# A change to a kernel

A Trainium2 kernel in Tile for eight cores. Each change is traced through the code before it is run; then its result is given, and at the end why.

## The inputs

From the reference program:

~~~python
D_MODEL = 2048
BATCH = 1
SEQ = 256
DEPTH = 1
GRID_W = 64
CTX_LEN = 256
N_HEADS_ATTN = 16
HEAD_DIM = 64
D_ATTN = N_HEADS_ATTN * HEAD_DIM
D_MIX = D_MODEL
D_CONV = D_MIX - D_ATTN
N_CONV_GROUPS = 16
CONV_WIDTH = 3
WIN_H = 8
WIN_W = 16
ROW_BLOCK = 2
D_FF = 5632
ROPE_BASE = 10000.0
EPS = 1e-6
N_MOD = 9
SPLITS = (D_ATTN, 2 * D_ATTN, 3 * D_ATTN, 3 * D_ATTN + D_CONV, 3 * D_ATTN + 2 * D_CONV)
D_IN = 3 * D_ATTN + 3 * D_CONV
kernel_name = "hybrid_na_shortconv_macaron_dit_layer"
_drawn_inputs = setup_float32
def setup_float32(seed: int = 0) -> dict:
    key = jax.random.key(0)
    ks = jax.random.split(key, 24)
    f32 = jnp.float32
    L, D = DEPTH, D_MODEL
    def nrm(k, shape, s):
        return jax.random.normal(k, shape, f32) * s
    def gain(k, shape):
        return 1.0 + 0.05 * jax.random.normal(k, shape, f32)
    return {
        "x": nrm(ks[0], (BATCH, SEQ, D), 1.0),
        "c": nrm(ks[1], (BATCH, D), 1.0),
        "ctx": nrm(ks[2], (BATCH, CTX_LEN, D), 1.0),
        "c_ctx": nrm(ks[3], (D,), 1.0),
        "w_ada": nrm(ks[4], (L, D, N_MOD * D), 0.5 * D ** -0.5),
        "b_ada": nrm(ks[5], (L, N_MOD * D), 0.02),
        "ff1_norm": gain(ks[6], (L, D)),
        "ff1_w_in": nrm(ks[7], (L, D, 2 * D_FF), D ** -0.5),
        "ff1_w_out": nrm(ks[8], (L, D_FF, D), D_FF ** -0.5),
        "mix_norm": gain(ks[9], (L, D)),
        "w_in": nrm(ks[10], (L, D, D_IN), D ** -0.5),
        "q_norm": gain(ks[11], (L, HEAD_DIM)),
        "k_norm": gain(ks[12], (L, HEAD_DIM)),
        "rpb": nrm(ks[13], (L, N_HEADS_ATTN, 2 * WIN_H - 1, 2 * WIN_W - 1), 0.1),
        "conv_w": nrm(ks[14], (L, CONV_WIDTH, D_CONV), CONV_WIDTH ** -0.5),
        "conv_b": nrm(ks[15], (L, D_CONV), 0.02),
        "out_norm_attn": gain(ks[16], (L, D_ATTN)),
        "out_norm_conv": gain(ks[17], (L, D_CONV)),
        "w_out": nrm(ks[18], (L, D_MIX, D), D_MIX ** -0.5),
        "ff2_norm": gain(ks[19], (L, D)),
        "ff2_w_in": nrm(ks[20], (L, D, 2 * D_FF), D ** -0.5),
        "ff2_w_out": nrm(ks[21], (L, D_FF, D), D_FF ** -0.5),
    }
def setup_float32(seed=0):
    import zlib
    import numpy as np
    out = dict(_drawn_inputs(seed))
    spreads = {}
    factors = {'ff1_norm': 7.116,
     'mix_norm': 2.911,
     'q_norm': 8.0,
     'k_norm': 8.0,
     'rpb': 40.716,
     'conv_b': 64.0,
     'out_norm_attn': 25.79,
     'out_norm_conv': 25.75,
     'ff2_norm': 8.0}
    for name, (base, spread) in spreads.items():
        noise = np.random.default_rng([zlib.crc32(name.encode()), seed]).standard_normal(out[name].shape)
        drawn = base * np.exp(spread * noise) if base else spread * noise
        out[name] = __import__('jax').numpy.asarray(drawn.astype(out[name].dtype))
    for name, factor in factors.items():
        out[name] = (out[name] * factor).astype(out[name].dtype)
    return out
def setup_inputs():
    return {k: jnp.asarray(v).astype(jnp.bfloat16) for k, v in setup_float32(0).items()}
~~~

## The kernel

This version passes the check below. Parts that the changes do not touch are left out, as marked.

~~~python
import numpy as np
import ml_dtypes
import concourse.bass as bass
import concourse.tile as tile
from concourse import mybir
BF = mybir.dt.bfloat16
F32 = mybir.dt.float32
F16 = mybir.dt.float16
HS = 2.0 ** -6
ALU = mybir.AluOpType
ACT = mybir.ActivationFunctionType
AX = mybir.AxisListType
GROUPS = [list(range(8))]
D = 2048
EPS = 1e-6
_ALL = ("core_a", "core_b", "hbm")
def input_shard_spec():
    return {
        "ff1_norm": (None, _ALL),
        "mix_norm": (None, _ALL),
        "ff2_norm": (None, _ALL),
        "rpb": (None, _ALL, None, None),
        "conv_w": (None, None, _ALL),
        "conv_b": (None, _ALL),
        "out_norm_attn": (None, _ALL),
        "out_norm_conv": (None, _ALL),
        "ff1_w_out": (None, _ALL, None),
    }
def _tables():
# ... lines 30 to 35 left out
    rope = np.stack([np.tile(cs.T, (2, 1)), np.tile(sn.T, (2, 1))], 1).astype(np.float32)
# ... lines 37 to 41 left out
    mask = np.tile(m, (2, 4))[::-1]
# ... lines 43 to 49 left out
def kernel(tc, ins, outs):
# ... lines 51 to 55 left out
    SYNC = mybir.DependencyInfo(mybir.DependencyClass.Sync, mybir.DependencyReason.DATA)
    ET = mybir.EngineType
# ... lines 58 to 63 left out
    ):
        def T(shape, dt=F32, name=None, tag=None, pool=ap, **kw):
            return pool.tile(shape, dt, name=name, tag=tag or name, **kw)
        nbank = [0]
        rot = list(range(8))
        def PS(shape, dt=F32, bank=None):
            b = rot[nbank[0] % len(rot)] if bank is None else bank
            nbank[0] += bank is None
            return pp.tile(shape, dt, name=f"bank{b}", tag=f"bank{b}")
        hist = []
        DEPTH = [4]
        def bulk(out, in_, depth=None, after=None):
            depth = depth or DEPTH[0]
            i = nc.sync.dma_start(out=out, in_=in_)
            if len(hist) >= depth:
                tc.add_manual_dep(i.ins, hist[-depth].ins.name, SYNC, reason="throttle")
            if after is not None:
                tc.add_manual_dep(i.ins, after.ins.name, SYNC, reason="throttle")
            hist.append(i)
            return i
# ... lines 84 to 102 left out
        ADA_SLOT = {1: "wq0", 0: "wq1", 4: "wm0", 3: "wm1", 2: "wm2", 5: "ada", 7: ("ffin9", "ffin11", "ffin13", "ffin15"), 6: ("ffin8", "ffin10", "ffin12", "ffin14"), 8: "ada"}
        def load_ada(j, after=None):
            if isinstance(ADA_SLOT[j], tuple):
                ada_sb[j] = [wp.tile([128, 4, 256], BF, name=f"ada{j}_{q}", tag=t) for q, t in enumerate(ADA_SLOT[j])]
                for q, t in enumerate(ada_sb[j]):
                    bulk(t[:], wada[:, q * 4:(q + 1) * 4, bass.ds(pid * 256 + j * 2048, 256)])
                return
            t = wp.tile([128, 16, 256], BF, name=f"ada{j}", tag=ADA_SLOT[j])
            for hf in range(2):
                bulk(t[:, hf * 8:(hf + 1) * 8, :], wada[:, hf * 8:(hf + 1) * 8, bass.ds(pid * 256 + j * 2048, 256)], after=after)
                after = None
            ada_sb[j] = t
# ... lines 115 to 118 left out
        def load_brow(j, tag):
            brow[j] = T([1, 256], BF, f"brow{j}", tag=tag)
            return nc.sync.dma_start(out=brow[j][:], in_=ins["b_ada"][:, bass.ds(pid * 256 + j * 2048, 256)])
# ... lines 122 to 126 left out
        eyf = T([128, 128], F32, "eyf", pool=cp)
        w1v = ins["ff1_w_in"][0].rearrange("(k p) (s c) -> p k s c", p=128, s=2)
        w2v = ins["ff2_w_in"][0].rearrange("(k p) (s c) -> p k s c", p=128, s=2)
        def load_ffin(v, nm, ks, ts, after=None):
            for k in ks:
                t = wp.tile([128, 2, 704], BF, name=f"{nm}{k}", tag=f"ffin{k}")
                bulk(t[:], v[:, k, :, bass.ds(pid * 704, 704)], after=after)
                after = None
                ts[k] = t
        w1 = {}
        load_ffin(w1v, "w1_", range(3), w1)
        w1o = [wp.tile([128, 2, 2048], BF, name=f"w1o{i}", tag=f"wq{i}") for i in (2,)]
# ... lines 139 to 149 left out
        def ars(dst, src, scale, nm):
            nc.scalar.activation(dst, src, ACT.Abs_reciprocal_sqrt, bias=eps[nm][:], scale=scale)
# ... lines 152 to 171 left out
        def norm_a(i, t, nm):
            ss = T([128, 1], F32, f"{nm}ss{i}")
            junk = T([128, 2048], BF, f"junk{nm}{i}", tag="snd0")
            nc.scalar.activation(junk[:], t[:], ACT.Square, accum_out=ss[:])
            rs = T([128, 1], F32, f"{nm}rs{i}")
            if nm == "x":
                ars(rs[:], ss[:], 1.0 / D, "o")
            else:
                rsqrt(rs[:], ss[:], 1.0 / D, EPS, [128, 1], f"{nm}{i}")
            nc.vector.tensor_scalar(t[:].bitcast(F16), t[:], rs[:], None, ALU.mult)
        def norm_b(xT, i, t):
            t16 = t[:].bitcast(F16)
            for g in range(2):
                ps = PS([128, 8, 128], F16)
                for k in range(8):
                    kk = g * 8 + k
                    nc.tensor.transpose(ps[:, k, :], t16[:, kk * 128:(kk + 1) * 128], ident16[:])
                (nc.vector.tensor_copy if g else nc.scalar.copy)((xT[g][:, :, i * 128:(i + 1) * 128] if isinstance(xT, list) else xT[:, g * 8:(g + 1) * 8, i * 128:(i + 1) * 128]), ps[:])
# ... lines 190 to 205 left out
        def ada_mm(j, bank=None, hs=(0, 1), ps=None):
            ps = PS([128, 2, 2], F32, bank) if ps is None else ps
            for h in hs:
                for k in range(16):
                    nc.tensor.matmul(ps[:, h, :], lhsT=ada_sb[j][:, k, h * 128:(h + 1) * 128], rhs=csv[:, k, :], start=(k == 0), stop=(k == 15))
            return ps
        class AdaVec:
            def __init__(self, j, tags, nv=1):
                self.j, self.k, self.n = j, 0, nv
                self.acc = [T([128, 256], F32, f"acc{a}{j}", tag=tags[a]) for a in range(2)]
                self.out = [T([128, 256], F16, f"accx{a}") for a in range(2)]
            def step(self, n):
                for i in range(self.k, self.k + n):
                    k, v, a = (i, 0, i % 2) if self.n == 1 else (i // 2, i % 2, i % 2)
                    w = ada_sb[self.j]
                    w = w[k // 4][:, k % 4, :] if isinstance(w, list) else w[:, k, :]
                    c = csf[:, k, v:v + 1]
                    dst = self.out[a] if i >= 16 * self.n - 2 else self.acc[a]
                    if i < 2:
                        nc.vector.tensor_scalar(dst[:], w, c, None, ALU.mult)
                    else:
                        nc.vector.scalar_tensor_tensor(dst[:], w, c, self.acc[a][:], ALU.mult, ALU.add)
                self.k += n
            def cols(self, bank=None, ps=None):
                ps = PS([128, 2, 2], F32, bank) if ps is None else ps
                sets = [self.out] if self.n == 1 else [[o] for o in self.out]
                c = 3 - len(sets)
                for h in range(2):
                    for v, outs in enumerate(sets):
                        for a, o in enumerate(outs):
                            nc.tensor.matmul(ps[:, h, v:v + c], lhsT=o[:, h * 128:(h + 1) * 128], rhs=ones[:, 0:c], start=(a == 0), stop=(a == len(outs) - 1))
                return ps
            def row(self, *a, **kw):
                return sum_row(self.j, [o[:] for o in self.out], *a, **kw)
        def sum_row(j, outs, name, dt, mul, tag=None, bank=None):
            ps = PS([128, 256], F32, bank)
            for a, o in enumerate(outs):
                nc.tensor.matmul(ps[:], lhsT=ones[:], rhs=o, start=(a == 0), stop=False)
            nc.tensor.matmul(ps[:], lhsT=ones[0:1, :], rhs=brow[j][:], start=False, stop=True)
            o = T([128, 256], dt, name, tag=tag)
            nc.scalar.activation(o[:], ps[:], ACT.Copy, scale=mul)
            return o
        class AdaProd(AdaVec):
            def __init__(self, j, tags, nv=1, pool=ap, outs=("tb1", "rbc")):
                self.j, self.k, self.n, self.sums = j, 0, nv, []
                self.m = 32 // len(tags) // 2
                self.pr = [T([128, self.m, 256], F16, f"pr{j}{a}", tag=t, pool=pool) for a, t in enumerate(tags)]
                self.out = [T([128, 256], F16, f"accy{a}", tag=outs[a]) for a in range(nv)]
            def step(self, n):
                for i in range(self.k, self.k + n):
                    (v, k), m = divmod(i, 16), self.m
                    w = ada_sb[self.j]
                    w = w[k // 4][:, k % 4, :] if isinstance(w, list) else w[:, k, :]
                    nc.scalar.activation(self.pr[k // m][:, k % m, :], w, ACT.Copy, scale=csf[:, k, v:v + 1])
                    if k % m == m - 1:
                        self.sums += [(v, k // m, h) for h in (4, 2, 1) if 2 * h <= m] + ([(v, k // m, 0)] if k >= m else [])
                self.k += n
            def add(self, n=1):
                for _ in range(min(n, len(self.sums))):
                    v, q, h = self.sums.pop(0)
                    p, o = self.pr[q], self.out[v]
                    if h == 0:
                        nc.vector.tensor_tensor(o[:], o[:], p[:, 0, :], ALU.add)
                    elif h == 1:
                        nc.vector.tensor_tensor(p[:, 0, :] if q else o[:], p[:, 0, :], p[:, 1, :], ALU.add)
                    else:
                        nc.vector.tensor_tensor(p[:, 0:h, :], p[:, 0:h, :], p[:, h:2 * h, :], ALU.add)
        def bias2(j, b=None):
            src = (pt[:, 12:30] if b is None else b[:]).rearrange("p (c j) -> p j c", c=2)[:, j]
            return src.unsqueeze(2).to_broadcast([128, 2, 2])
        def ada_scale(j, grow, dst, mul=1.0, bank=None, ps=None):
            ps = ada_mm(j, bank) if ps is None else ps
            t = T([128, 2, 2], F32, f"adat{j}")
            nc.vector.tensor_tensor(t[:], ps if isinstance(ps, bass.AP) else ps[:], bias2(j, pb1), ALU.add)
            g = pt[:, grow:grow + 2].unsqueeze(2).to_broadcast([128, 2, 2])
            if mul != 1.0:
                nc.vector.scalar_tensor_tensor(dst, t[:], float(mul), g, ALU.mult, ALU.mult)
            else:
                nc.vector.tensor_tensor(dst, t[:], g, ALU.mult)
        def ada_shift(j, dst, bank=None):
            ps = ada_mm(j, bank)
            return nc.vector.tensor_tensor(dst, ps[:], bias2(j), ALU.add)
        def ada_gate(j, dst, mul):
            ps = ada_mm(j)
            nc.vector.tensor_tensor(dst, ps[:], bias2(j), ALU.add)
            if mul != 1.0:
                nc.vector.tensor_scalar(dst, dst, mul, None, ALU.mult)
        def ag(out, in_, pat, stream=None, extra=()):
            pairs = [(out, in_, pat)] + list(extra)
            with tc.collective(replica_groups=GROUPS, shared_outs=[o for o, _, _ in pairs], sems=1, stream=stream) as cc:
                (recv,) = cc.sems
                n = 0
                for o, i, p in pairs:
                    n += cc.remote_dma_broadcast_einops(o, i, remote_sem=recv, repeat=p, sizes={"a": 4, "p": 16} if "(a p)" in p else None)
                cc.wait_inc(recv, n, acquire=[o for o, _, _ in pairs])
        def ag2(out, in_, out2, in2, mid=None):
            with tc.collective(replica_groups=GROUPS, shared_outs=[out, out2], sems=2) as cc:
                r0, r1 = cc.sems
                n0 = cc.remote_dma_broadcast_einops(out, in_, remote_sem=r0, repeat="R p f -> S p R f")
                if mid:
                    mid()
                n1 = cc.remote_dma_broadcast_einops(out2, in2, remote_sem=r1, repeat="R p f -> S p R f")
                cc.wait_inc(r0, n0, acquire=[out])
                cc.wait_inc(r1, n1, acquire=[out2])
        def a2a(out, in_, stream=None):
            with tc.collective(replica_groups=GROUPS, shared_outs=[out], sems=1, stream=stream) as cc:
                (recv,) = cc.sems
                n = cc.remote_dma_broadcast_einops(out, in_, remote_sem=recv, rearrange="R p S f -> S p R f")
                cc.wait_inc(recv, n, acquire=[out])
        def keep_warm(n, src=None, bank=None):
            ps = PS([128, 512], F32, bank)
            for _ in range(n):
                nc.tensor.matmul(ps[:], lhsT=ident, rhs=xt[0][:, 0:512].bitcast(F16) if src is None else src, start=True, stop=True)
# ... lines 319 to 326 left out
        def modulate_k(dst, src, mods, k, v):
            g, b = mods[:, k // 2, k % 2, v:v + 1], mods[:, k // 2, k % 2, 2 + v:3 + v]
            if k % 2:
                return nc.scalar.activation(dst, src, ACT.Identity, bias=b, scale=g)
            return nc.vector.tensor_scalar(dst, src, g, b, ALU.mult, ALU.add)
        def lhs_in(w, k, f):
            c = f * 128 if f < 5 else (768 + (f - 5) * 128 if f < 10 else 640)
            return w[k][:].rearrange("p s c -> p (s c)")[:, c:c + 128]
# ... lines 335 to 339 left out
        def silu_to(src, n, nm, p=128):
            t = T([128, n], F32, nm, tag={"s5x": "s50", "s5c": "s51"}.get(nm, nm))
            nc.scalar.activation(t[:p], src, ACT.Silu)
            return t
        def swiglu(dst, s, lo, hi):
            nc.vector.scalar_tensor_tensor(dst[0:64], lo, HS, s[0:64], ALU.mult, ALU.mult)
            if hi is not None:
                nc.vector.scalar_tensor_tensor(dst[64:128], hi, HS, s[64:128], ALU.mult, ALU.mult)
# ... lines 348 to 360 left out
        tc.add_manual_dep(i.ins, hist[-1].ins.name, SYNC, reason="throttle")
# ... lines 362 to 382 left out
        w1o = [wp.tile([128, 2, 2048], BF, name=f"w1o{i}", tag=f"wq{i}") for i in range(2)] + w1o
# ... lines 384 to 386 left out
        wo = wp.tile([128, 16, 256], BF, name="wo", tag="wo")
        wov = ins["w_out"][0].rearrange("(k p) c -> p k c", p=128)
        wmix = [wp.tile([128, 16, 2, 128], BF, name=f"wmix{i}", tag=f"wm{i}") for i in range(3)]
# ... lines 390 to 393 left out
        def load_mix(i, pieces=range(8), after=None):
            for p in pieces:
                k, s = p % 4 * 4, p // 4
                bulk(wmix[i][:, k:k + 4, s, :], wmv[:, k:k + 4, 2 * i + s, bass.ds(pid * 128, 128)], after=after)
                after = None
# ... lines 399 to 428 left out
            def __init__(self, w, h, n, nm):
                self.w, self.h, self.n, self.nm = w, h, n, nm
                ps = PS([128, n], F32)
                for k in range(16):
                    nc.tensor.matmul(ps[:], lhsT=lhs_in(w, k, 10), rhs=h(k), start=(k == 0), stop=(k == 15))
                self.prev = ps[64:128, :]
                self.s5 = silu_to(ps[0:64, :], n, f"s5{nm}", 64)
            def pair(self, i, dst, dst5):
                n = self.n
                ps = PS([128, 2, n], F32)
                for s in range(2):
                    for k in range(16):
                        nc.tensor.matmul(ps[:, s, :], lhsT=lhs_in(self.w, k, 5 * s + i), rhs=self.h(k), start=(k == 0), stop=(k == 15))
                s = silu_to(ps[:, 0, :], n, f"sil{i % 2}")
                swiglu(dst, s, self.prev, ps[0:64, 1, :])
                self.prev = ps[64:128, 1, :]
                if i == 4:
                    swiglu(dst5, self.s5, self.prev, None)
# ... lines 447 to 461 left out
        def mods_done():
            nc.vector.tensor_scalar(gate1[:], a2.cols()[:], 0.5 / HS, None, ALU.mult)
            nc.vector.scalar_tensor_tensor(gate1[:], bias2(2), 0.5 / HS, gate1[:], ALU.mult, ALU.add)
            nc.vector.tensor_tensor(s2[:], a3.cols()[:], bias2(3), ALU.add)
            shx.shift(s2[:, :, 0])
            shc.shift(s2[:, :, 1])
# ... lines 468 to 478 left out
        EV, OD = range(0, 16, 2), (range(1, 12, 2), range(13, 16, 2))
        class FF2In:
            def __init__(self, w, h, n, nm):
                self.w, self.h, self.n, self.nm = w, h, n, nm
                self.ps0 = PS([128, n + 1], F32)
            def first(self, ks):
                for k in ks:
                    nc.tensor.matmul(self.ps0[:], lhsT=lhs_in(self.w, k, 10), rhs=self.h(k)[:, 0:self.n + 1], start=(k == 0), stop=(k == 15), skip_group_check=True)
            def begin(self, rb):
                n, self.rb, ps = self.n, rb, self.ps0
                bi = T([128, 1], F32, f"ffb5{self.nm}")
                nc.scalar.copy(bi[:], ps[:, n:n + 1])
                t = T([128, n], F32, f"fft5{self.nm}", tag="cgs")
                nc.vector.tensor_tensor(t[:], ps[:, 0:n], rb, ALU.mult)
                self.prev = (t[64:128], bi[64:128])
                self.s5 = T([128, n], F32, f"s5{self.nm}", tag=f"s5{self.nm[-1]}")
                nc.scalar.activation(self.s5[0:64], t[0:64], ACT.Silu, bias=bi[0:64], scale=1.0)
            def pair(self, i, ks, ps=None):
                n = self.n
                ps = PS([128, 2, n + 1], F32) if ps is None else ps
                for s in range(2):
                    for k in ks:
                        nc.tensor.matmul(ps[:, s, :], lhsT=lhs_in(self.w, k, 5 * s + i), rhs=self.h(k)[:, 0:n + 1], start=(k == 0 and s == 0), stop=(k == 15), skip_group_check=True)
                return ps
# ... lines 503 to 515 left out
        def shard_T(src, nm):
            o = T([128, 2, 256], F32, nm)
            ps = PS([128, 2, 256], BF)
            for h in range(2):
                for t in range(2):
                    nc.tensor.transpose(ps[:, h, t * 128:(t + 1) * 128], src[:, t, h * 128:(h + 1) * 128], ident)
            nc.scalar.copy(o[:], ps[:])
            return o
        perm16 = T([128, 128], F16, "perm16", pool=cp)
        nc.vector.tensor_copy(perm16[:], cbf[:, 384:512])
        qg = T([128, 2], F32, "qg")
# ... lines 527 to 530 left out
        cgb = T([128, 2], F32, "cgb")
        nc.vector.tensor_scalar(cgb[:, 0:1], pt[:, 7:8], 1.0 / HS, None, ALU.mult)
        nc.vector.tensor_tensor(cgb[:, 1:2], pt[:, 7:8], pt[:, 11:12], ALU.mult)
        ars(warm[:], ones[:, 0:1], 1.0, "o")
# ... lines 535 to 540 left out
        def ff1_out_part(hid, half, snd, Ss):
            for S in Ss:
                d = S * 2 + half
                ps = PS([128, 256], F32)
                for k in range(6):
                    nc.tensor.matmul(ps[:], lhsT=w1o[k // 2][:, k % 2, d * 128:(d + 1) * 128], rhs=hid[:, k, :], start=(k == 0), stop=(k == 5))
                i = (nc.vector.tensor_copy if S % 2 else nc.scalar.copy)(snd[:, S, :], ps[:])
            return i
        def resid(dst, rcv, base, gate, fill=()):
            fill = list(fill) + [lambda: None] * 3
            nc.vector.tensor_tensor(rcv[:, 0:4, :], rcv[:, 0:4, :], rcv[:, 4:8, :], ALU.add)
            fill[0]()
            nc.vector.tensor_tensor(rcv[:, 0:2, :], rcv[:, 0:2, :], rcv[:, 2:4, :], ALU.add)
            fill[1]()
            nc.vector.tensor_tensor(rcv[:, 0, :], rcv[:, 0, :], rcv[:, 1, :], ALU.add)
            nc.vector.scalar_tensor_tensor(dst, rcv[:, 0, :], gate, base, ALU.mult, ALU.add)
        def stats_col(dst, srcs, n, bank=None, copy=None):
            m = n // 128
            ps = PS([128, m], F32, bank)
            for t in range(m):
                for i, q in enumerate(srcs):
                    nc.tensor.matmul(ps[:, t:t + 1], lhsT=q[:, t * 128:(t + 1) * 128], rhs=ones[:, 0:1], start=(i == 0), stop=(i == len(srcs) - 1))
            return (copy or nc.vector.tensor_copy)(dst, ps[:])
        def rstd_cols(r8, m, nm):
            r = T([128, m], F32, f"rc{nm}")
            nc.vector.tensor_reduce(r[:], r8.rearrange("p r m -> p m r"), AX.X, ALU.add)
            rsqrt(r[:], r[:], HS * HS / D, HS * HS * EPS, [128, m], f"c{nm}")
            return r
        def diags(r, m, first=0):
            dg = [T([128, 128], F32, f"dg{first + j}") for j in range(m)]
            for j in range(m):
                nc.vector.tensor_scalar(dg[j][:], eyf[:], r[:, j:j + 1], None, ALU.mult)
            return dg
        def bcast_diags(dst, dg, bank=None):
            ps = PS([128, len(dg), 128], F32, bank)
            for j, d in enumerate(dg):
                nc.tensor.matmul(ps[:, j, :], lhsT=onesf[:], rhs=d[:], start=True, stop=True)
            nc.scalar.copy(dst, ps[:])
        def bcast_cols(dst, r, m, nm):
            bcast_diags(dst, diags(r, m))
        FT = {"x": "xnT", "f0": "tok0", "f1": "tok1"}
        class Share:
            def __init__(self, n, nm):
                self.n, self.nm, self.m = n, nm, n // 128
                self.xb = T([128, 2, n + 2], F16, f"xb{nm}")
                self.sq = T([128, 2, n], BF, f"sq{nm}", tag="hsqq" if nm == "f1" else "sq")
                if nm == "c":
                    self.hf = [T([128, 8, n + 2], F16, f"full{nm}{h}", tag=("cnTa", "cnTb")[h]) for h in range(2)]
                    self.h = lambda k: self.hf[k % 2][:, k // 2, :]
                else:
                    self.full = T([128, 8, 2, n + 2], F16, f"full{nm}", tag=FT[nm])
                    self.h = lambda k: self.full[:, k // 2, k % 2, :]
                self.bufs()
            def shift(self, sh):
                nc.vector.tensor_copy(self.xb[:, :, self.n:self.n + 2], sh.unsqueeze(2).to_broadcast([128, 2, 2]))
            def half(self, h, x1, gm):
                i = nc.vector.tensor_scalar(self.xb[:, h, 0:self.n], x1, gm, None, ALU.mult)
                nc.scalar.activation(self.sq[:, h, :], x1, ACT.Square)
                return i
            def bufs(self):
                self.r8 = T([128, 8, self.m], F32, f"r8{self.nm}")
                self.col = T([128, self.m], F32, f"col{self.nm}")
            def stats(self, copy=None, bank=None):
                return stats_col(self.col[:], [self.sq[:, 0, :], self.sq[:, 1, :]], self.n, bank, copy=copy)
            def ap(self, h=None):
                if h is None:
                    return self.full[:].rearrange("p r h f -> p r (h f)"), self.xb[:].rearrange("p h f -> p (h f)")
                return self.hf[h][:], self.xb[:, h, :]
            def rstd(self):
                return rstd_cols(self.r8[:], self.m, self.nm)
        for qt in range(2):
            nc.vector.tensor_tensor(bias[:, qt], bias[:, qt], mask.unsqueeze(1).to_broadcast([128, 2, 256]), ALU.add)
        GA = "R p f -> S p R f"
        A2 = "R p S f -> S p R f"
        x1 = xTs
        x1c = cTs
        shx = Share(256, "x")
        shc = Share(256, "c")
        rx = [T([128, 8, 256], F16, f"rcvx{h}", tag=f"rcv{h}") for h in range(2)]
        rc = [T([128, 8, 256], F16, f"rcvc{h}", tag=f"tok{h}") for h in range(2)]
        cx = tc.collective(replica_groups=GROUPS, sems=9,
                           shared_outs=[t[:] for t in rx + rc] + [shx.full[:], shx.r8[:], shc.hf[0][:], shc.hf[1][:], shc.r8[:]])
        cc = cx.__enter__()
        sm = cc.sems
        LO, HI = range(4), range(4, 8)
        last = [None]
        def send(hid, half, rcv, sem, mid={}):
            snd = T([128, 8, 256], F16, f"snd{half}")
            for S in range(8):
                last[0] = ff1_out_part(hid, half, snd, range(S, S + 1))
                if S in mid:
                    mid[S]()
            return cc.remote_dma_broadcast_einops(rcv[half][:], snd[:], remote_sem=sem, rearrange=A2)
        grow = []
        def row5():
            return sum_row(5, [p5[:, a, :] for a in range(2)], "grow", F16, 1.0)
        a7 = AdaVec(7, ("ta0", "tb0"))
        a6 = AdaProd(6, ("ffin1", "ffin3", "ffin5", "ffin7"), pool=wp, outs=("yc",))
        def a67(n7, n6, d=0):
            a7.step(n7)
            a6.step(n6)
            a6.add(d)
        n = send(hidx, 0, rx, sm[0], {0: mods_done, 3: lambda: a67(1, 0), 4: lambda: a67(1, 0), 5: lambda: a67(1, 1), 6: lambda: a67(1, 1), 7: lambda: a67(1, 1)})
        cc.wait_inc(sm[0], n, acquire=[rx[0][:]])
        n = send(hidx, 1, rx, sm[1], {S: lambda: a67(1, 1) for S in range(8)})
        resid(x1[:, 0, :], rx[0], xTs[:, 0, :], gate1[:, 0, 0:1])
        shx.half(0, x1[:, 0, :], g2[:, 0, 0:1])
        cc.wait_inc(sm[1], n, acquire=[rx[1][:]])
        def x_res():
            resid(x1[:, 1, :], rx[1], xTs[:, 1, :], gate1[:, 1, 0:1])
            shx.half(1, x1[:, 1, :], g2[:, 1, 0:1])
            o, i = shx.ap()
            return cc.remote_dma_broadcast_einops(o, i, remote_sem=sm[2], repeat=GA)
        nx = []
        g3 = T([128, 2, 2], F32, "g3")
        s3 = T([128, 2, 2], F32, "s3")
        nc0 = send(hidc, 0, rc, sm[4], {0: lambda: a67(1, 1), 1: lambda: a67(1, 1), 2: lambda: (a67(1, 1), grow.append(row5())),
                                        3: lambda: nx.append(x_res()), 4: lambda: a67(0, 1), 5: lambda: a67(0, 1), 6: lambda: a67(0, 0, 3), 7: lambda: a67(0, 0, 3)})
        load_mix(1, range(3, 6), after=last[0])
# ... lines 660 to 666 left out
        for S in range(1, 8):
            snd_last = ff1_out_part(hidc, 1, snd, range(S, S + 1))
            if S < 4:
                a6.add(2)
        nc1 = cc.remote_dma_broadcast_einops(rc[1][:], snd[:], remote_sem=sm[5], rearrange=A2)
        cc.wait_inc(sm[4], nc0, acquire=[rc[0][:]])
        def core_sum(r8, m, nm):
            r = T([128, m], F32, f"cs{nm}")
            last[0] = nc.vector.tensor_reduce(r[:], r8.rearrange("p r m -> p m r"), AX.X, ALU.add)
            return r
        rcx = core_sum(shx.r8[:], 2, "x")
        load_mix(1, range(6, 8), after=last[0])
        ars(rcx[:], rcx[:], HS * HS / D, "d")
        qT = T([128, 256], F16, "qT")
        kT = T([128, 512], F16, "kT")
        vv = T([128, 4, 128], BF, "vv")
        rbx = T([128, 256], F32, "rbx")
        def proj(s, h, ks=range(16), ps=None, bank=None):
            ks, ks0 = list(ks), 0
            ps = PS([128, 257], F32, bank) if ps is None else ps
            for k in ks:
                assert k == 0 or ps is not None
                nc.tensor.matmul(ps[:], lhsT=wmix[s // 2][:, k, s % 2, :], rhs=h(k)[:, 0:257], start=(k == ks0), stop=(k == 15))
            return ps
        def scaled(ps, rb, nm, tag):
            b = T([128, 1], F32, f"b{nm}")
            if nm == "c1":
                nc.vector.tensor_scalar(b[:], ps[:, 256:257], HS, None, ALU.mult)
            else:
                nc.vector.tensor_copy(b[:], ps[:, 256:257])
            t = T([128, 256], F32, f"t{nm}", tag=tag)
            nc.vector.tensor_tensor(t[:], ps[:, 0:256], rb, ALU.mult)
            return t, b
        def head_a(ps, rb, j, nm, tag, dt):
            t, b = scaled(ps, rb, nm, tag)
            sq = T([128, 256], BF, f"hsq{nm}")
            nc.scalar.activation(sq[:], t[:], ACT.Square, bias=b[:], scale=1.0)
            g = T([128, 256], dt, f"hg{nm}")
            nc.vector.tensor_scalar(g[:], t[:], b[:], qg[:, j:j + 1], ALU.add, ALU.mult)
            return g, sq
        def head_ss(sq, bank):
            ps = PS([128, 256], F32, bank)
            nc.tensor.matmul(ps[:], lhsT=blk, rhs=sq[:], start=True, stop=True)
            return ps
        def head_sqrt(ps, nm, tag):
            r = T([128, 256], F32, f"hr{nm}", tag=tag)
            ars(r[:], ps[:], 1.0, "h")
            return r
        def head_rot_mm(g, bank):
            ps = PS([128, 256], F32, bank)
            nc.tensor.matmul(ps[:], lhsT=perm16[:], rhs=g[:], start=True, stop=True)
            return ps
        def rot_a(g, ta):
            t1 = T([128, 256], F16, "rot1", tag=ta)
            nc.vector.tensor_tensor(t1[:], g[:], rope[:, 0, :], ALU.mult)
            return t1
        def rot_b(pr, tb):
            t2 = T([128, 256], F16, "rot2", tag=tb)
            nc.vector.tensor_tensor(t2[:], pr[:], rope[:, 1, :], ALU.mult)
            return t2
        def v_T(ps, rb, nm, tag, t0):
# ... lines 728 to 733 left out
            def fin(bank):
                pv = PS([128, 2, 128], BF, bank)
                for tt in range(2):
                    nc.tensor.transpose(pv[:, tt, :], vb[:, tt * 128:(tt + 1) * 128], ident)
                return lambda: nc.scalar.copy(vv[:, t0:t0 + 2, :], pv[:])
            return fin
        BB = [rot[(nbank[0] + i) % 8] for i in range(8)]
        conv1 = proj(4, hmx, bank=BB[0])
        dgx = [T([128, 128], F32, f"dg{j}") for j in range(2)]
        def dgj(j):
            return lambda: nc.vector.tensor_scalar(dgx[j][:], eyf[:], rcx[:, j:j + 1], None, ALU.mult)
        resid(x1c[:, 0, :], rc[0], cTs[:, 0, :], gate1[:, 0, 1:2], [dgj(0), dgj(1)])
        i = shc.half(0, x1c[:, 0, :], g2[:, 0, 1:2])
# ... lines 747 to 749 left out
        cc.wait_inc(sm[5], nc1, acquire=[rc[1][:]])
        conv2 = proj(5, hmx, range(8), bank=BB[1])
        bcast_diags(rbx[:].rearrange("p (a b) -> p a b", a=2), dgx, BB[2])
        proj(5, hmx, range(8, 16), conv2)
        resid(x1c[:, 1, :], rc[1], cTs[:, 1, :], gate1[:, 1, 1:2])
        i = shc.half(1, x1c[:, 1, :], g2[:, 1, 1:2])
        load_ffin(w2v, "w2_", range(2, 16, 2), w2, after=i)
        o, i = shc.ap(1)
        nh1 = cc.remote_dma_broadcast_einops(o, i, remote_sem=sm[7], repeat=GA)
        qp = proj(0, hmx, range(12), bank=BB[3])
        here = shc.stats(nc.scalar.copy, BB[2])
        proj(0, hmx, range(12, 16), qp)
        n2 = cc.remote_dma_broadcast_einops(shc.r8[:], shc.col[:], remote_sem=sm[8], repeat=GA)
        cc.wait_inc(sm[6], nh0, acquire=[shc.hf[0][:]])
# ... lines 764 to 768 left out
        ada8 = ada_sb[8] = wp.tile([128, 16, 256], BF, name="ada8", tag=ADA_SLOT[8])
        def load_ada8(hf, after=None):
            bulk(ada8[:, hf * 8:(hf + 1) * 8, :], wada[:, hf * 8:(hf + 1) * 8, bass.ds(pid * 256 + 8 * 2048, 256)], after=after)
        load_ada8(0)
        w2l = wp.tile([128, 4, 256], BF, name="w2l", tag="w2l")
        w2ov = ins["ff2_w_out"][0].rearrange("(r f) c -> f r c", r=8)
        hmc = shc.h
        cvf = [T([128, 8, 128], BF, f"cvf{t}", tag=("snd0", "cTs")[t]) for t in range(2)]
        cvs = [T([128, 128], BF, f"cvs{t}") for t in range(2)]
        c8 = T([128, 8, 2], F32, "c8")
        ccol = T([128, 2], F32, "ccol")
        csq = T([128, 256], BF, "csq")
        af = [T([128, 8, 128], BF, f"af{qt}", tag=f"rcv{qt}") for qt in range(2)]
        a8 = [T([128, 8, 1], F32, f"a8{qt}") for qt in range(2)]
        acol = [T([128, 1], F32, f"acol{qt}") for qt in range(2)]
        ff0 = [T([128, 8, 130], F16, f"fullf0{h}", tag=("tok0", "snd1")[h]) for h in range(2)]
        xb0 = [T([128, 130], F16, f"xbf0{h}") for h in range(2)]
        ff1 = T([128, 8, 2, 130], F16, "fullf1", tag="tok1")
        xb1 = T([128, 2, 130], F16, "xbf1")
        f8 = [T([128, 16, 1], F32, "r8f0"), T([128, 8, 1], F32, "r8f1")]
        fcol = [T([128, 2], F32, "colf0"), T([128, 1], F32, "colf1")]
        cx = tc.collective(replica_groups=GROUPS, sems=9, shared_outs=[c8[:], ff1[:]] + [t[:] for t in cvf + af + a8 + ff0 + f8])
        cc = cx.__enter__()
        sm = cc.sems
        def gather(pairs, sem):
            return sum(cc.remote_dma_broadcast_einops(o, i, remote_sem=sem, repeat=GA) for o, i in pairs)
        def gate_wo(q):
            nc.gpsimd.tensor_tensor(wo[:, q * 4:q * 4 + 4, :], wo[:, q * 4:q * 4 + 4, :], grow[0][:].unsqueeze(1).to_broadcast([128, 4, 256]), ALU.mult)
        for q in range(4):
            gate_wo(q)
        c1t, c1b = scaled(conv1, rbx[:], "c1", "sil1")
        c2t, c2b = scaled(conv2, rbx[:], "c2", "tc0")
        nc.scalar.activation(c1t[:], c1t[:], ACT.Identity, bias=c1b[:], scale=HS)
        gq, sqq = head_a(qp, rbx[:], 0, "q", "ta0", F16)
        kp = proj(1, hmx, range(8), bank=BB[4])
        prq = head_rot_mm(gq, BB[5])
        ssq = head_ss(sqq, BB[6])
        proj(1, hmx, range(8, 16), kp)
        t1q = rot_a(gq, "tb0")
        nc.vector.scalar_tensor_tensor(zp[:, 1:257], c2t[:], c2b[:], c1t[:], ALU.add, ALU.mult)
        t2q = rot_b(prq, "cgs")
        rq = head_sqrt(ssq, "q", "s50")
        rcc = core_sum(shc.r8[:], 2, "c")
        ars(rcc[:], rcc[:], HS * HS / D, "d")
        nc.vector.tensor_tensor(t1q[:], t1q[:], t2q[:], ALU.add)
        nc.vector.tensor_tensor(qT[:], t1q[:], rq[:], ALU.mult)
        gk, sqk = head_a(kp, rbx[:], 1, "k", "ta1", F16)
        dgc = diags(rcc, 2)
        kcp = proj(1, hmc, range(0, 16, 2), bank=BB[7])
        x1t = [[T([128, 128], F32, "x1t0", tag="csd"), T([128, 128], F32, "x1t1", tag="xbc")], [T([128, 256], F32, "x1t2", tag="xbx")]]
        pxt = PS([128, 2, 256], F32, BB[5])
        for t in range(2):
            for h in range(2):
                nc.tensor.transpose(pxt[:, t, h * 128:(h + 1) * 128], x1[:, h, t * 128:(t + 1) * 128], eyf[:])
        prk = head_rot_mm(gk, BB[0])
        ssk = head_ss(sqk, BB[1])
        H = [slice(0, 128), slice(128, 256)]
        for h in range(2):
            nc.scalar.copy(x1t[0][h][:], pxt[:, 0, H[h]])
        nc.scalar.copy(x1t[1][0][:], pxt[:, 1, :])
        rbc = T([128, 256], F32, "rbc")
        bcast_diags(rbc[:].rearrange("p (a b) -> p a b", a=2), dgc, BB[2])
        proj(1, hmc, range(1, 16, 2), kcp)
        rk = head_sqrt(ssk, "k", "tc1")
        t1k = rot_a(gk, "tb1")
        t2k = rot_b(prk, "s51")
        nc.vector.tensor_tensor(t1k[:], t1k[:], t2k[:], ALU.add)
        nc.vector.tensor_tensor(kT[:, 0:256], t1k[:], rk[:], ALU.mult)
        gc, sqc_ = head_a(kcp, rbc[:], 1, "kc", "sil0", F32)
        UNITS = [(qt, h) for qt in range(2) for h in range(2)]
        SB = [BB[5], BB[6], BB[0], BB[3]]
        scb = {u: PS([128, 512], F32, SB[i]) for i, u in enumerate(UNITS)}
        def qk(u, lo):
            qt, h = u
            hp = slice(h * 64, (h + 1) * 64)
            ks = slice(lo * 256, (lo + 1) * 256)
            nc.tensor.matmul(scb[u][:, ks], lhsT=qT[hp, qt * 128:(qt + 1) * 128], rhs=kT[hp, ks], start=False, stop=True, skip_group_check=True)
        mx = T([128, 2, 4], F32, "mx")
        nm = T([128, 4], F32, "nm")
        def lmax(i):
            nc.vector.tensor_reduce(mx[:, 0, i:i + 1], scb[UNITS[i]][:, 0:256], AX.X, ALU.max, negate=True)
        for i, u in enumerate(UNITS):
            nc.tensor.matmul(scb[u][:, 0:256], lhsT=anti, rhs=bias[:, u[0], u[1], :], start=True, stop=False, skip_group_check=True)
        for i, u in enumerate(UNITS):
            qk(u, 0)
        vp = proj(2, hmx, range(4), bank=BB[1])
        ps76 = PS([128, 2, 2, 2], F32, BB[7])
        a7.cols(ps=ps76[:, 0])
        a6.cols(ps=ps76[:, 1])
        sskc = head_ss(sqc_, BB[4])
        proj(2, hmx, range(4, 13), vp)
        rkc = head_sqrt(sskc, "kc", "ta0")
        nc.scalar.activation(warm[:], rkc[:, 0:1], ACT.Exp, scale=0.0)
        for i in range(3):
            lmax(i)
        ada_scale(7, 4, g3[:], HS, None, ps76[:, 0])
        nc.vector.tensor_tensor(s3[:], ps76[:, 1], bias2(6), ALU.add)
        nc.vector.tensor_tensor(kT[:, 256:512], gc[:], rkc[:], ALU.mult)
        lmax(3)
        for u in UNITS:
            qk(u, 1)
        proj(2, hmx, range(13, 16), vp)
        ypc = PS([128, 256], F32, BB[2])
        for i in range(3):
            nc.tensor.matmul(ypc[:], lhsT=tap[i], rhs=zp[:, i:i + 256], start=(i == 0), stop=(i == 2))
        vcp = proj(2, hmc, bank=BB[4])
        yc = T([128, 256], F32, "yc")
        ycg = T([128, 256], F32, "ycg", tag="tb0")
        prt = [T([128, 2, 512], F16, f"pr{qt}", tag=("hidx", "hidc")[qt]) for qt in range(2)]
        sums = T([128, 4], F32, "sums")
        dgs = {}
        def soft_a(u):
            qt, h = u
            i = qt * 2 + h
            nc.vector.tensor_reduce(mx[:, 1, i:i + 1], scb[u][:, 256:512], AX.X, ALU.max, negate=True)
            nc.vector.tensor_tensor(nm[:, i:i + 1], mx[:, 0, i:i + 1], mx[:, 1, i:i + 1], ALU.min)
            nc.scalar.activation(prt[qt][:, h, :], scb[u][:], ACT.Exp, bias=nm[:, i:i + 1], accum_out=sums[:, i:i + 1])
        def soft_b(u):
            qt, h = u
            i = qt * 2 + h
            nc.vector.reciprocal(sums[:, i:i + 1], sums[:, i:i + 1])
            dgs[u] = T([128, 128], F16, f"sdg{i}")
            nc.vector.tensor_scalar(dgs[u][:], ident16[:], sums[:, i:i + 1], None, ALU.mult)
        def soft_c(u):
            qt, h = u
            ps = PS([128, 4, 128], F32, SB[qt * 2 + h])
            for kt in range(4):
                nc.tensor.matmul(ps[:, kt, :], lhsT=prt[qt][:, h, kt * 128:(kt + 1) * 128], rhs=dgs[u][:], start=True, stop=True)
            pT = T([128, 4, 128], F16, f"pT{qt}{h}", tag={(0, 0): "tb1", (1, 0): "rbc"}.get(u))
            return pT, ps
        def soft_d(u, pT):
            (nc.vector.tensor_copy if u[1] else nc.scalar.copy)(pT[0][:], pT[1][:])
            return pT[0]
        def pv(qt, pts):
            po = PS([128, 128], F32, SB[qt * 2])
            for kt in range(4):
                for h in range(2):
                    hp = slice(h * 64, (h + 1) * 64)
                    nc.tensor.matmul(po[hp], lhsT=vv[:, kt, hp], rhs=pts[h][:, kt, :], start=(kt == 0), stop=(kt == 3), skip_group_check=True)
            asn = T([128, 128], BF, f"asn{qt}")
            asq = T([128, 128], BF, f"asq{qt}")
            nc.vector.tensor_scalar(asn[:], po[:], pt[:, 6:7], None, ALU.mult)
            nc.scalar.activation(asq[:], po[:], ACT.Square)
            return asn, asq
# ... lines 913 to 918 left out
        p00, p01 = soft_c((0, 0)), soft_c((0, 1))
        conv0 = proj(3, hmx, range(2), bank=BB[7])
        vx_out = vx_fin(BB[1])
        p10, p11 = soft_c((1, 0)), soft_c((1, 1))
        proj(3, hmx, range(2, 4), conv0)
        vc_out = vc_fin(BB[4])
        proj(3, hmx, range(4, 16), conv0)
        p00 = soft_d((0, 0), p00)
        vx_out()
        p01 = soft_d((0, 1), p01)
        p10 = soft_d((1, 0), p10)
        vc_out()
        p11 = soft_d((1, 1), p11)
        nc.scalar.activation(ycg[:], ypc[:], ACT.Identity, bias=cgb[:, 1:2], scale=cgb[:, 0:1])
        nc.vector.tensor_scalar(yc[:], ypc[:], 1.0 / HS, pt[:, 11:12], ALU.mult, ALU.add)
        c0b = T([128, 1], F32, "bc0")
        nc.vector.tensor_copy(c0b[:], conv0[:, 256:257])
        c0t = T([128, 256], F32, "tc0_", tag="sil1")
        nc.vector.tensor_tensor(c0t[:], conv0[:, 0:256], rbx[:], ALU.mult)
        asn0, asq0 = pv(0, (p00, p01))
        na = [gather([(af[0][:], asn0[:])], sm[0])]
        nc.vector.scalar_tensor_tensor(yc[:], c0t[:], c0b[:], yc[:], ALU.add, ALU.mult)
        nc.scalar.activation(csq[:], yc[:], ACT.Square)
        nc.vector.scalar_tensor_tensor(cvs[0][:], c0t[:, H[0]], c0b[:], ycg[:, H[0]], ALU.add, ALU.mult)
        ncv = [gather([(cvf[0][:], cvs[0][:])], sm[2])]
        asn1, asq1 = pv(1, (p10, p11))
        i = nc.vector.scalar_tensor_tensor(cvs[1][:], c0t[:, H[1]], c0b[:], ycg[:, H[1]], ALU.add, ALU.mult)
        keep_warm(4, wo[:, 14:16, :].rearrange("p a b -> p (a b)"), SB[3])
        stats_col(acol[0][:], [asq0[:]], 128, BB[4])
        stats_col(ccol[:], [csq[:]], 256, BB[7])
        nc8 = gather([(c8[:], ccol[:])], sm[4])
        i = stats_col(acol[1][:], [asq1[:]], 128, BB[1])
        na8 = gather([(a8[t][:], acol[t][:]) for t in range(2)], sm[8])
        na.append(gather([(af[1][:], asn1[:])], sm[1]))
        load_ffin(w2v, "w2_", (9,), w2, after=i)
        ncv.append(gather([(cvf[1][:], cvs[1][:])], sm[3]))
        nc.scalar.activation(warm[:], sums[:, 0:1], ACT.Abs_reciprocal_sqrt, bias=eps["o"][:], scale=1.0)
        for h in range(2):
            nc.vector.tensor_copy(xb0[h][:, 128:130], s3[:, h, 0:1].to_broadcast([128, 2]))
        nc.vector.tensor_copy(xb1[:, :, 128:130], s3[:, :, 0].unsqueeze(2).to_broadcast([128, 2, 2]))
        cc.wait_inc(sm[0], na[0], acquire=[af[0][:]])
        cc.wait_inc(sm[2], ncv[0], acquire=[cvf[0][:]])
        cc.wait_inc(sm[4], nc8, acquire=[c8[:]])
        cc.wait_inc(sm[8], na8, acquire=[a8[t][:] for t in range(2)])
        cc.wait_inc(sm[1], na[1], acquire=[af[1][:]])
        cc.wait_inc(sm[3], ncv[1], acquire=[cvf[1][:]])
        def w_out_mm(s, src, ps, cols=slice(0, 256), rs=range(8)):
            for r in rs:
                nc.tensor.matmul(ps[:], lhsT=src[:, r, :], rhs=wo[:, s * 8 + r, cols], start=(r == 0), stop=(r == 7))
            return ps
        def rcol(r8, m, nm):
            r = core_sum(r8[:], m, nm)
            ars(r[:], r[:], 1.0 / 1024, "o")
            return r
        x2t = x1t
        pas = [w_out_mm(0, af[0], PS([128, 256], F32, SB[0]))]
        ras = [rcol(a8[t], 1, f"a{t}") for t in range(2)]
        rcs = rcol(c8, 2, "cv")
        for h in range(2):
            nc.vector.scalar_tensor_tensor(x2t[0][h][:], pas[0][:, H[h]], ras[0][:, 0:1], x1t[0][h][:], ALU.mult, ALU.add)
        pcs = [w_out_mm(1, cvf[0], PS([128, 128], F32, (SB[2], SB[3])[h]), H[h]) for h in range(2)]
        pas.append(w_out_mm(0, af[1], PS([128, 256], F32, SB[1]), rs=range(1)))
        nf = []
        junk = [T([128, 256], BF, f"jf{t}", tag="csq") for t in range(1)]
        for h in range(2):
            nc.vector.scalar_tensor_tensor(x2t[0][h][:], pcs[h][:], rcs[:, 0:1], x2t[0][h][:], ALU.mult, ALU.add)
        for h in range(2):
            px = PS([128, 128], F32, (BB[4], SB[0])[h])
            nc.tensor.transpose(px[:], x2t[0][h][:], eyf[:])
            if h == 0:
                w_out_mm(0, af[1], pas[1], rs=range(1, 3))
                nc.vector.tensor_scalar(xb0[h][:, 0:128], px[:], g3[:, h, 0:1], None, ALU.mult)
            else:
                i = nc.scalar.activation(xb0[h][:, 0:128], px[:], ACT.Copy, scale=g3[:, h, 0:1])
            nf.append(gather([(ff0[h][:], xb0[h][:])], sm[5 + h]))
        load_ffin(w2v, "w2_", (11,), w2, after=i)
        w_out_mm(0, af[1], pas[1], rs=range(3, 8))
        pc1 = w_out_mm(1, cvf[1], PS([128, 256], F32, BB[7]))
        for h in range(2):
            nc.scalar.activation(junk[0][:, 0:128], x2t[0][h][:], ACT.Square, accum_out=fcol[0][:, h:h + 1])
        nf[1] += gather([(f8[0][:].rearrange("p (r h) o -> p r (h o)", h=2), fcol[0][:])], sm[6])
        nc.vector.scalar_tensor_tensor(x2t[1][0][:], pas[1][:], ras[1][:, 0:1], x1t[1][0][:], ALU.mult, ALU.add)
        nc.vector.scalar_tensor_tensor(x2t[1][0][:], pc1[:], rcs[:, 1:2], x2t[1][0][:], ALU.mult, ALU.add)
        rot[:] = [BB[i] for i in (1, 2, 3, 7, 4, 0, 5, 6)]
        nbank[0] = 0
        cc.wait_inc(sm[5], nf[0], acquire=[ff0[0][:]])
        ff2 = FF2In(w2, lambda k: ff0[k % 2][:, k // 2, :], 128, "f0")
        ff2.first(EV)
        part0 = ff2.pair(0, EV)
        px = PS([128, 2, 128], F32, SB[1])
        for h in range(2):
            nc.tensor.transpose(px[:, h, :], x2t[1][0][:, H[h]], eyf[:])
        for h in range(2):
            xb_done = nc.vector.tensor_scalar(xb1[:, h, 0:128], px[:, h, :], g3[:, h, 0:1], None, ALU.mult)
        nf.append(gather([(ff1[:].rearrange("p r h f -> p r (h f)"), xb1[:].rearrange("p h f -> p (h f)"))], sm[7]))
        nc.scalar.activation(junk[0][:], x2t[1][0][:], ACT.Square, accum_out=fcol[1][:])
        nf[2] += gather([(f8[1][:], fcol[1][:])], sm[7])
        cc.wait_inc(sm[6], nf[1], acquire=[ff0[1][:], f8[0][:]])
        cc.wait_inc(sm[7], nf[2], acquire=[ff1[:], f8[1][:]])
        cx.__exit__(None, None, None)
        nc.scalar.activation(warm[:], g3[:, 0, 0:1], ACT.Silu)
        load_ada8(1, xb_done)
        load_ffin(w2v, "w2_", (13, 15), w2)
        for r in range(8):
            nc.sync.dma_start(out=w2l[r * 16:(r + 1) * 16], in_=ins["ff2_w_out"][0, r * 704 + 640:(r + 1) * 704, :].rearrange("(a p) c -> p a c", p=16)[:, :, bass.ds(pid * 256, 256)])
        a8v = AdaProd(8, ("rcv0", "rcv1"))
        load_brow(8, "rbx")
        a8v.step(8)
        w2o = [wp.tile([128, 2, 8, 256], BF, name=f"w2o{i}", tag=f"wq{i}") for i in range(3)]
# ... lines 1028 to 1071 left out
        def ff2_out(t, ps, cs, part=(0, 44)):
            seq = [(hid2[t][0][a // 2][:, r, a % 2, :], w2o[a // 2][:, a % 2, r, cs]) for a in range(3) for r in range(8)]
            seq += [(hid2[t][1][:, r, a, :], w2o[(3 + a) // 2][:, (3 + a) % 2, r, cs]) for a in range(2) for r in range(8)]
            seq += [(lo2[t][:, a, :], w2l[:, a, cs]) for a in range(4)]
            for i in range(*part):
                nc.tensor.matmul(ps, lhsT=seq[i][0], rhs=seq[i][1], start=(i == 0), stop=(i == 43))
        of = [T([128, 8, 256], BF, "of0", tag="rcv0"), T([128, 8, 256], BF, "of1", tag="rcv1")]
# ... lines 1079 to 1110 left out
~~~

## The check

Each version is built for the chip and then run in the instruction-level simulator with its race detector on. The run must end, and the outputs must be finite and agree with the reference within bounds. A version can fail by a data race, a semaphore race, a deadlock, NaN or inf, wrong values, a read of memory that it has not written, or a refusal by the build. The simulator fills memory that was never written with NaN and refuses most reads of bytes that still belong to an earlier tile. Tile gives a tile its slot at its first write; tiles of one tag take their slots in the order in which the code first writes them, while other ready work may be reordered; a deadlock over slots is found when the kernel is built.

## Change 1, to the kernel above

~~~diff
--- before.py
+++ after.py
@@ -635,7 +635,7 @@
         def row5():
             return sum_row(5, [p5[:, a, :] for a in range(2)], "grow", F16, 1.0)
         a7 = AdaVec(7, ("ta0", "tb0"))
-        a6 = AdaProd(6, ("ffin1", "ffin3", "ffin5", "ffin7"), pool=wp, outs=("yc",))
+        a6 = AdaProd(6, ("ffin1", "ffin3", "ffin5", "ffin7"), pool=wp, outs=("xbf1",))
         def a67(n7, n6, d=0):
             a7.step(n7)
             a6.step(n6)
@@ -784,7 +784,6 @@
         ff0 = [T([128, 8, 130], F16, f"fullf0{h}", tag=("tok0", "snd1")[h]) for h in range(2)]
         xb0 = [T([128, 130], F16, f"xbf0{h}") for h in range(2)]
         ff1 = T([128, 8, 2, 130], F16, "fullf1", tag="tok1")
-        xb1 = T([128, 2, 130], F16, "xbf1")
         f8 = [T([128, 16, 1], F32, "r8f0"), T([128, 8, 1], F32, "r8f1")]
         fcol = [T([128, 2], F32, "colf0"), T([128, 1], F32, "colf1")]
         cx = tc.collective(replica_groups=GROUPS, sems=9, shared_outs=[c8[:], ff1[:]] + [t[:] for t in cvf + af + a8 + ff0 + f8])
@@ -816,19 +815,13 @@
         dgc = diags(rcc, 2)
         kcp = proj(1, hmc, range(0, 16, 2), bank=BB[7])
         x1t = [[T([128, 128], F32, "x1t0", tag="csd"), T([128, 128], F32, "x1t1", tag="xbc")], [T([128, 256], F32, "x1t2", tag="xbx")]]
-        pxt = PS([128, 2, 256], F32, BB[5])
-        for t in range(2):
-            for h in range(2):
-                nc.tensor.transpose(pxt[:, t, h * 128:(h + 1) * 128], x1[:, h, t * 128:(t + 1) * 128], eyf[:])
+        proj(1, hmc, range(1, 9, 2), kcp)
         prk = head_rot_mm(gk, BB[0])
         ssk = head_ss(sqk, BB[1])
         H = [slice(0, 128), slice(128, 256)]
-        for h in range(2):
-            nc.scalar.copy(x1t[0][h][:], pxt[:, 0, H[h]])
-        nc.scalar.copy(x1t[1][0][:], pxt[:, 1, :])
         rbc = T([128, 256], F32, "rbc")
         bcast_diags(rbc[:].rearrange("p (a b) -> p a b", a=2), dgc, BB[2])
-        proj(1, hmc, range(1, 16, 2), kcp)
+        proj(1, hmc, range(9, 16, 2), kcp)
         rk = head_sqrt(ssk, "k", "tc1")
         t1k = rot_a(gk, "tb1")
         t2k = rot_b(prk, "s51")
@@ -852,17 +845,12 @@
         for i, u in enumerate(UNITS):
             qk(u, 0)
         vp = proj(2, hmx, range(4), bank=BB[1])
-        ps76 = PS([128, 2, 2, 2], F32, BB[7])
-        a7.cols(ps=ps76[:, 0])
-        a6.cols(ps=ps76[:, 1])
         sskc = head_ss(sqc_, BB[4])
         proj(2, hmx, range(4, 13), vp)
         rkc = head_sqrt(sskc, "kc", "ta0")
         nc.scalar.activation(warm[:], rkc[:, 0:1], ACT.Exp, scale=0.0)
         for i in range(3):
             lmax(i)
-        ada_scale(7, 4, g3[:], HS, None, ps76[:, 0])
-        nc.vector.tensor_tensor(s3[:], ps76[:, 1], bias2(6), ALU.add)
         nc.vector.tensor_tensor(kT[:, 256:512], gc[:], rkc[:], ALU.mult)
         lmax(3)
         for u in UNITS:
@@ -943,7 +931,14 @@
         ncv = [gather([(cvf[0][:], cvs[0][:])], sm[2])]
         asn1, asq1 = pv(1, (p10, p11))
         i = nc.vector.scalar_tensor_tensor(cvs[1][:], c0t[:, H[1]], c0b[:], ycg[:, H[1]], ALU.add, ALU.mult)
-        keep_warm(4, wo[:, 14:16, :].rearrange("p a b -> p (a b)"), SB[3])
+        pxt = PS([128, 2, 256], F32, BB[2])
+        for t in range(2):
+            for h in range(2):
+                nc.tensor.transpose(pxt[:, t, h * 128:(h + 1) * 128], x1[:, h, t * 128:(t + 1) * 128], eyf[:])
+        ps76 = PS([128, 2, 2, 2], F32, SB[3])
+        a7.cols(ps=ps76[:, 0])
+        a6.cols(ps=ps76[:, 1])
+        keep_warm(2, wo[:, 14:16, :].rearrange("p a b -> p (a b)"), SB[1])
         stats_col(acol[0][:], [asq0[:]], 128, BB[4])
         stats_col(ccol[:], [csq[:]], 256, BB[7])
         nc8 = gather([(c8[:], ccol[:])], sm[4])
@@ -954,6 +949,13 @@
         ncv.append(gather([(cvf[1][:], cvs[1][:])], sm[3]))
         nc.scalar.activation(warm[:], sums[:, 0:1], ACT.Abs_reciprocal_sqrt, bias=eps["o"][:], scale=1.0)
         for h in range(2):
+            nc.vector.tensor_copy(x1t[0][h][:], pxt[:, 0, H[h]])
+        nc.vector.tensor_copy(x1t[1][0][:], pxt[:, 1, :])
+        ada_scale(7, 4, g3[:], HS, None, ps76[:, 0])
+        nc.vector.tensor_tensor(s3[:], ps76[:, 1], bias2(6), ALU.add)
+        for h in range(2):
+            if h == 0:
+                xb1 = T([128, 2, 130], F16, "xbf1")
             nc.vector.tensor_copy(xb0[h][:, 128:130], s3[:, h, 0:1].to_broadcast([128, 2]))
         nc.vector.tensor_copy(xb1[:, :, 128:130], s3[:, :, 0].unsqueeze(2).to_broadcast([128, 2, 2]))
         cc.wait_inc(sm[0], na[0], acquire=[af[0][:]])
~~~

### Trace

1. The hunks in order.
 - `a6` takes `outs=("xbf1",)` in place of `("yc",)`. This touches tag xbf1.
 - The early `xb1 = T(..., "xbf1")` is removed.
 - `pxt` leaves BB[5]: four transposes and three ScalarE copies into `x1t` go. The odd half of `kcp` is split into `range(1, 9, 2)` before `prk` and `range(9, 16, 2)` after `bcast_diags`.
 - `ps76` leaves BB[7], with `a7.cols`, `a6.cols`, `ada_scale(7, ...)` and the write of `s3`.
 - After `pv(1, ...)`, `pxt` comes in BB[2] and `ps76` in SB[3]. `keep_warm` drops to 2 matmuls in SB[1].
 - Before the `xb0` shift columns come three VectorE copies into `x1t`, then `g3` and `s3`; `xb1` is created in the loop at h == 0.

2. Tag xbf1: does the 512-byte `accy0` fit, and does its life end before `xb1`? `accy0` is [128,256] F16, 512 bytes per partition; `xb1` is 2·130·2 = 520 bytes. The slot takes the larger, which existed already, so nothing grows. `accy0` is first written in `a6.add` (h == 1, q == 0), far ahead. Its last reader is `a6.cols`, now after `pv(1)`. The first write of `xb1` is `tensor_copy(xb1[:, :, 128:130], s3...)`, after the write of `s3`, which reads `ps76`, which `a6.cols` wrote. So the second tile of the tag waits for a reader that stands earlier in the code and does not depend on `xb1`. No cycle.

3. Would `a6.out` have been overwritten had it stayed in yc? `yc` is written by `tensor_scalar(yc[:], ypc[:], ...)` before the new place of `a6.cols`. The tag move takes `accy0` out of that path, and `yc` now sits alone among the printed users of its tag.

4. Are the other inputs of the late `cols` calls still alive? `a7.out` are tags accx0 and accx1. After `a7` no AdaVec is printed; `a8v` is an AdaProd with its out in tb1. The `acc` tiles in ta0 and tb0 are dead: step counts are 5 in the first send, 8 in the second, 3 in the third, total 16, so the last two steps wrote `out`. `a6.cols` reads only `accy0`; its products in ffin1, 3, 5, 7 are read only by `add`. With m = 4 the sums are 2 + 3·3 = 11, drained in the sends, partly in lines left out that the diff does not touch. `accy0` is therefore complete as far as the change matters.

5. `kcp` split: trips 0, 2, ..., 14 start at k == 0. Then 1, 3, 5, 7 and 9, 11, 13, 15 follow, with `stop=(k == 15)` on the last. Each k occurs once. `ks0` is 0, so no second start occurs. Between the pieces come `prk` (BB[0]), `ssk` (BB[1]) and `bcast_diags` (BB[2]), none in BB[7]; a `first_mm` clears bits only in its own bank, as the PSUM page of the Trainium skill states, so the partial sum stands. Is hf[1] received before the earlier odd reads? `nh1` was sent on sm[7] of the previous collective; its wait lies in the left-out lines near 764 to 768, before the next collective. The first odd read stays after that place.

6. Bank BB[5]: with `pxt` gone its users are `prq`, read by `rot_b`, then scb[(0,0)]. The latter starts with `start=True` for the bias product, which clears the whole bank, so `qk(u, 1)` with `start=False` overwrites columns 256 to 511 and does not need `pxt` for anything. BB[7]: `kcp` is read by `scaled` inside `head_a`, then `conv0` starts with k = 0. Both removals are clean.

7. New `pxt` in BB[2]: the earlier tile is `ypc`, read by `ycg` on ScalarE and `yc` on VectorE, both earlier in the code. Size is 2·256·4 = 2048 bytes, one bank. The next BB[2] tile is the second entry of the new `rot`, `ff2.pair(0, EV)`, after the three copies. Each transpose writes 128 columns of its own; a start clearing bits does not touch data already written. Input is fp32, identity `eyf` fp32, output F32: unchanged operands.

8. New `ps76` in SB[3] = BB[3]: the earlier tile is the `soft_c((1, 1))` result, copied out by `soft_d((1, 1), p11)` before. Next is `pcs[1]`, later than `ada_scale` and the `s3` add. In `a7.cols` each h runs start on a = 0 and stop on a = 1 before the next h; `a6.cols` has one matmul with both flags per h. No open group loses its bits. Eight columns of four bytes all get written: v:v+2 for each h in both halves.

9. `keep_warm` in SB[1] = BB[6]: the earlier tile there is `soft_c((0, 1))`, copied by `soft_d`. Next is `pas[1]` in SB[1]. The warm tile is never read, so it is released on its matmuls. It could not hit an open accumulation: `pas[1]` begins after.

10. `x1t` is now written late. Is any reader earlier? The readers are the `x2t` updates after the waits; `x2t = x1t`. The copies precede them on VectorE and the semaphores come from Tile. The source `x1`, which is `xTs`, must live on: printed tags allocated between are rcv, snd, cTs, tok, hidx, hidc, ta, tb, sil, tc and the like, and none is named for xTs; its own tag is in a left-out line. Slots csd, xbc and xbx: `xbc` and `xbx` held the shares' send buffers, done with the previous collective; no other printed tile takes any of the three before the copies.

11. `g3` and `s3`: first readers are the `xb0` and `xb1` shift copies, then `tensor_scalar(xb0..., g3[:, h, 0:1])`. All follow the new writes. `bias2` reads `pt` and `pb1`, constants with no printed overwriter. `xb1` gets columns 128 to 129 here and 0 to 127 before its gather: fully written. VectorE takes only one PSUM input in each added instruction, the other being SBUF; outputs are SBUF.

12. Could the late work block a collective? The added PE and VectorE work needs only local data, and stands before the waits on sm[0] to sm[8]; the `xb` gathers follow. No semaphore count changes. Loop names `t` and `h` are reassigned, but later uses set them again, and `i` is reset by `stats_col(acol[1]...)` before `load_ffin` uses it.

13. Weighing: no fault found. The riskiest new access is the late read of `accy0` by `a6.cols`; the move to xbf1 and the creation of `xb1` after it close that. What remains is an unseen tag sharing with xTs or csd. The forecast is a pass.

Verdict before the run: it passes the check (chance of passing: 91 in 100).

### Result

The version passed the check.

## Why change 1 passed

A near version deadlocked:

~~~text
concourse.bass_interp.DeadlockException: Deadlock detected!
Tile yc_1812 (needed by I-1907, InstTensorScalarPtr from kernel.py::922) is waiting for a slot of tag 'yc' (without tag= or offset=, a tile's tag is its name) of pool 'act' (bufs=1); all of that tag's slots are held by accy0_1131.
Tile bank4_1944 (needed by I-1945, InstMatmult from kernel.py::938) is waiting for a slot of tag 'bank4' (without tag= or offset=, a tile's tag is its name) of pool 'ps' (bufs=1); all of that tag's slots are held by bank4_1791.
If the tiles on a line above must be live at the same time, raise bufs= for their tag or give some of them another tag.
[cut]
~~~

From that version to this one:

~~~diff
--- before.py
+++ after.py
@@ -636,5 +636,5 @@
             return sum_row(5, [p5[:, a, :] for a in range(2)], "grow", F16, 1.0)
         a7 = AdaVec(7, ("ta0", "tb0"))
-        a6 = AdaProd(6, ("ffin1", "ffin3", "ffin5", "ffin7"), pool=wp, outs=("yc",))
+        a6 = AdaProd(6, ("ffin1", "ffin3", "ffin5", "ffin7"), pool=wp, outs=("xbf1",))
         def a67(n7, n6, d=0):
             a7.step(n7)
@@ -785,5 +785,4 @@
         xb0 = [T([128, 130], F16, f"xbf0{h}") for h in range(2)]
         ff1 = T([128, 8, 2, 130], F16, "fullf1", tag="tok1")
-        xb1 = T([128, 2, 130], F16, "xbf1")
         f8 = [T([128, 16, 1], F32, "r8f0"), T([128, 8, 1], F32, "r8f1")]
         fcol = [T([128, 2], F32, "colf0"), T([128, 1], F32, "colf1")]
@@ -956,4 +955,6 @@
         nc.vector.tensor_tensor(s3[:], ps76[:, 1], bias2(6), ALU.add)
         for h in range(2):
+            if h == 0:
+                xb1 = T([128, 2, 130], F16, "xbf1")
             nc.vector.tensor_copy(xb0[h][:, 128:130], s3[:, h, 0:1].to_broadcast([128, 2]))
         nc.vector.tensor_copy(xb1[:, :, 128:130], s3[:, :, 0].unsqueeze(2).to_broadcast([128, 2, 2]))
~~~

The change moves `a6.cols(ps=ps76[:, 1])` behind `pv(1, (p10, p11))`, so `accy0`, which it reads, lives much longer. The place most likely to break is the slot `accy0` occupies.

In the near version that slot is `yc`, and its message says pool 'act' has bufs=1. `nc.vector.tensor_scalar(yc[:], ypc[:], ...)` is the first write of `yc` and needs that slot, held by `accy0_1131`. `accy0` is released only after `a6.cols`, which now stands later. The message also shows bank4_1944, for a matmul, waiting on bank4_1791; the rest is cut. Counted from the line numbers of the two diffs, line 938 of the near version is the transpose into `pxt`. That tile takes BB[2], whose tile before it is `ypc`, so bank4_1791 is `ypc`. The numbers agree: three matmuls of `ypc`, the tile of `vcp` and its 16 matmuls lead from 1791 to yc_1812. This closes the cycle: `ypc` is not released before the `yc` write reads it, that write waits for `accy0`, `accy0` waits for `a6.cols`, and `a6.cols` stands behind the `pxt` transposes in TensorE's order.

Here `outs=("xbf1",)` frees `yc`, and `xb1` is first written by `nc.vector.tensor_copy(xb1[:, :, 128:130], s3[:, :, 0]...)`. `s3` comes from `ps76[:, 1]`, which `a6.cols` fills, so `accy0`'s last reader precedes `xb1`. The run does not show that the later `xb1 = T(...)` was needed as well, since a tile takes its slot at its first write. The rule, from the statement on Tile under the check and from the message, is that a tile takes its slot at first write and, with bufs=1, waits until the earlier holder is released. In the kernel before the change, `a6.cols` stood before the `yc` write.

On a chip. No chip run of this version is shown, and a pass in the simulator leaves that open.

The trace in hindsight. The forecast was right, and step 2 decided it: `accy0`'s last reader comes before `xb1`'s first write, through `s3`. Step 3 came near the rival failure but named it wrongly: "Would `a6.out` have been overwritten had it stayed in yc?" The true effect is a wait for the slot that deadlocks, as the message shows. Step 10 is right that `xbc` and `xbx` held the shares' send buffers and that no other printed tile takes the three tags before the copies; only the end of the previous collective was taken from lines not printed. Step 4 is wrong that the sums of `a6` are drained "partly in lines left out": the printed calls add 3 + 3 in the third send and 2 for each of S = 1, 2 and 3 after it, 12 in all for the 11 sums, and all 16 steps of `a6` come before them. Step 5 rested on left-out lines for the sm[7] wait, and step 10 for the tag of `xTs`. The pass settles these doubts for the simulator only.

To carry over. When a change moves the last read of a tile later, find the next tile of its tag in a bufs=1 pool and check that the new tile's first write does not have to come before that read, directly, through the order of any engine or through a wait for another slot.
